# A change to a kernel

A Trainium2 kernel in Tile. Each change is traced through the code before it is run; then its result is given, and at the end why.

## The inputs

From the reference program:

~~~python
D_MODEL = 1024
BATCH = 1
SEQ = 2048
DEPTH = 1
DEC_BATCH = 1
DEC_SEQ = 256
PAST_LEN = 128
D_PLE = 256
CHUNK = 64
N_DIR = 2
EPS = 1e-6
GLA_HEADS = 4
GLA_KEY = D_MODEL // 2
GLA_VAL = D_MODEL
GLA_DK = GLA_KEY // GLA_HEADS
GLA_DV = GLA_VAL // GLA_HEADS
GLA_RANK = 16
GLA_TAU = 16.0
SSD_WIDTH = D_MODEL
SSD_HEADDIM = 64
SSD_HEADS = SSD_WIDTH // SSD_HEADDIM
SSD_GROUPS = 4
SSD_HPG = SSD_HEADS // SSD_GROUPS
SSD_STATE = 128
SSD_CONV = 5
SSD_XBC = SSD_WIDTH + 2 * SSD_GROUPS * SSD_STATE
MIX_WIDTH = GLA_VAL + SSD_WIDTH
SPLIT_SIZES = (GLA_KEY, GLA_KEY, GLA_VAL, GLA_VAL, N_DIR * GLA_RANK,
               SSD_WIDTH, SSD_XBC, N_DIR * SSD_HEADS)
IN_WIDTH = (2 * GLA_KEY + 2 * GLA_VAL + N_DIR * GLA_RANK
            + SSD_WIDTH + SSD_XBC + N_DIR * SSD_HEADS)
kernel_name = "hybrid_gla_ssd_parallel_encoder"
_drawn_inputs = setup_inputs
def setup_inputs(seed: int = 0) -> dict:
    key = jax.random.key(seed)
    ks = jax.random.split(key, 24)
    nrm = jax.random.normal
    f32 = jnp.float32
    dt0 = jnp.exp(jax.random.uniform(ks[12], (DEPTH, N_DIR, SSD_HEADS), f32,
                                     float(np.log(1e-3)), float(np.log(1e-1))))
    return {
        "x_prompt": nrm(ks[0], (BATCH, SEQ, D_MODEL), f32),
        "x_sample": nrm(ks[1], (DEC_BATCH, DEC_SEQ, D_MODEL), f32),
        "p_prompt": nrm(ks[2], (DEPTH, BATCH, SEQ, D_PLE), f32),
        "p_sample": nrm(ks[3], (DEPTH, DEC_BATCH, DEC_SEQ, D_PLE), f32),
        "norm_g": 1.0 + 0.02 * nrm(ks[4], (DEPTH, D_MODEL), f32),
        "w_in": nrm(ks[5], (DEPTH, D_MODEL, IN_WIDTH), f32) * D_MODEL ** -0.5,
        "w_gla_gate": nrm(ks[6], (DEPTH, N_DIR, GLA_RANK, GLA_KEY), f32) * GLA_RANK ** -0.5,
        "b_gla_gate": 0.1 * nrm(ks[7], (DEPTH, N_DIR, GLA_KEY), f32),
        "gla_onorm_g": 1.0 + 0.02 * nrm(ks[8], (DEPTH, GLA_DV), f32),
        "conv_w": nrm(ks[9], (DEPTH, SSD_CONV, SSD_XBC), f32) * SSD_CONV ** -0.5,
        "conv_b": 0.02 * nrm(ks[10], (DEPTH, SSD_XBC), f32),
        "dt_bias": dt0 + jnp.log(-jnp.expm1(-dt0)),
        "a_log": jnp.log(jax.random.uniform(ks[11], (DEPTH, N_DIR, SSD_HEADS), f32, 1.0, 16.0)),
        "d_skip": 1.0 + 0.1 * nrm(ks[13], (DEPTH, SSD_HEADS), f32),
        "ssd_norm_g": 1.0 + 0.02 * nrm(ks[14], (DEPTH, SSD_WIDTH), f32),
        "w_out": nrm(ks[15], (DEPTH, MIX_WIDTH, D_MODEL), f32) * MIX_WIDTH ** -0.5,
        "w_ple_gate": nrm(ks[16], (DEPTH, D_MODEL, D_MODEL), f32) * D_MODEL ** -0.5,
        "w_ple_proj": nrm(ks[17], (DEPTH, D_PLE, D_MODEL), f32) * D_PLE ** -0.5,
        "ple_norm_g": 1.0 + 0.02 * nrm(ks[18], (DEPTH, D_MODEL), f32),
        "final_norm_g": 1.0 + 0.02 * nrm(ks[19], (D_MODEL,), f32),
    }
def setup_inputs(seed=0):
    import zlib
    import numpy as np
    out = dict(_drawn_inputs(seed))
    spreads = {}
    factors = {'norm_g': 2.942,
     'b_gla_gate': 4.23,
     'gla_onorm_g': 23.759,
     'conv_b': 20.976,
     'ssd_norm_g': 42.888,
     'ple_norm_g': 200.0,
     'final_norm_g': 22.763,
     'd_skip': 63.655}
    for name, (base, spread) in spreads.items():
        noise = np.random.default_rng([zlib.crc32(name.encode()), seed]).standard_normal(out[name].shape)
        drawn = base * np.exp(spread * noise) if base else spread * noise
        out[name] = __import__('jax').numpy.asarray(drawn.astype(out[name].dtype))
    for name, factor in factors.items():
        out[name] = (out[name] * factor).astype(out[name].dtype)
    return out
~~~

## The kernel

This version passes the check below. Parts that the changes do not touch are left out, as marked.

~~~python
import math
from contextlib import ExitStack
import concourse.bass as bass
import concourse.tile as tile
from concourse import mybir
from concourse._compat import with_exitstack
F32 = mybir.dt.float32
F32R = mybir.dt.float32r
AF = mybir.ActivationFunctionType
ALU = mybir.AluOpType
PSUM = bass.MemoryType.PSUM
DRAM = bass.MemoryType.DRAM
P = 128
T = 256
C = 128
NBP, NBS = 8, 1
# ... lines 17 to 22 stand in the diff
QS = 128 ** -0.5
CLAMP = -40.0 * TAU
@with_exitstack
def hybrid(ctx, tc, xT, pT, wsec, wsmall, wlast, wproj, wgate, bgate, norm_g, gla_g,
           conv_w, conv_b, dt_bias, a_log, d_skip, ssd_g, ple_g, fin_g, levels, out):
    nc = tc.nc
    ve, sc, po, te, sy = nc.vector, nc.scalar, nc.gpsimd, nc.tensor, nc.sync
    const = ctx.enter_context(tc.tile_pool(name="const", bufs=1))
    dram = ctx.enter_context(tc.tile_pool(name="scratch", bufs=1, space=DRAM))
# ... lines 32 to 34 left out
    banks = {"pj": 4, "p1": 3, "p2": 1}
    def bank(tag, shape, name):
        return pp.tile(shape, F32, name=name, tag=tag, bufs=banks[tag])
    uD = [dram.tile([P, KT, T], F32, name=f"uD{b}") for b in range(NB)]
    lrD = [dram.tile([96, T], F32, name=f"lrD{b}") for b in range(NB)]
    fbD = [dram.tile([32, T], F32, name=f"fbD{b}") for b in range(NB)]
    tmD = [dram.tile([P, 4, 48], F32, name=f"tmD{b}") for b in range(NB)]
    ebD = [dram.tile([32, T], F32, name=f"ebD{b}") for b in range(NB)]
    mixD = [dram.tile([8, P, 2, T], F32, name=f"mixD{b}") for b in range(NB)]
    ssD = [dram.tile([8, 1, T], F32, name=f"ssD{b}") for b in range(NB)]
    rD = [dram.tile([NH, T], F32, name=f"rD{b}") for b in range(NB)]
    zD = [dram.tile([P, 2, T], F32, name=f"zD{b}") for b in range(NB)]
    UD = [[dram.tile([P, 2, T], F32, name=f"UD{b}_{q}") for q in range(2)] for b in range(NB)]
    SbD = [dram.tile([2, P, T], F32, name=f"SbD{b}") for b in range(NB)]
    hD = [dram.tile([P, KT, T], F32, name=f"hD{b}") for b in range(NB)]
    h1D = [dram.tile([P, KT, T], F32, name=f"h1D{b}") for b in range(NB)]
    ident = const.tile([P, P], F32, name="ident")
    po.memset(ident, 0.0)
    po.affine_select(out=ident, in_=ident, compare_op=ALU.not_equal, fill=1.0, base=0,
# ... lines 54 to 56 left out
    po.memset(mask, 1.0)
    ve.tensor_copy(one, mask[:, 0, 0:1])
    ones = one.to_broadcast([P, P])
    po.memset(mask, 0.0)
    po.affine_select(out=mask[:, 0, :], in_=mask[:, 0, :], compare_op=ALU.is_gt, fill=1.0, base=0,
                     pattern=[[-1, C]], channel_multiplier=1)
    po.affine_select(out=mask[:, 1, :], in_=mask[:, 1, :], compare_op=ALU.is_ge, fill=1.0, base=0,
# ... lines 64 to 89 left out
    dtb = vec("dtb", dt_bias, [32, 1])
# ... lines 91 to 96 left out
    po.affine_select(out=dirm[:, 0:1], in_=dirm[:, 0:1], compare_op=ALU.is_ge, fill=0.0, base=15,
                     pattern=[[0, 1]], channel_multiplier=-1)
    po.affine_select(out=dirm[:, 1:2], in_=dirm[:, 1:2], compare_op=ALU.is_ge, fill=0.0, base=-16,
                     pattern=[[0, 1]], channel_multiplier=1)
# ... lines 101 to 113 left out
            hi, lo = (wpool.tile([P, 4, T], F32R, name=f"w{q}_{tag}_{kh}", tag=f"w{q}", bufs=8) for q in "hl")
# ... lines 115 to 120 left out
    def load_u(src, name, hi_eng):
        u = new_u(name)
        for kh in range(2):
            raw = upool.tile([P, 4, T], F32, name=f"{name}_r{kh}", tag="uraw", bufs=2)
            sy.dma_start(raw, src[:, 4 * kh:4 * kh + 4, :])
            split(raw, u[kh][0], u[kh][1], hi_eng, po)
        return u
# ... lines 128 to 137 left out
    def total(ps, x, tag, name, hi_eng, lo_eng):
        hl = tmp(tag, [P, 2, T], name, F32R)
        hi, lo = hl[:, 0, :], hl[:, 1, :]
        split(x, hi, lo, hi_eng, lo_eng)
        te.matmul(ps, lhsT=ones, rhs=hi, start=True, stop=False)
        te.matmul(ps, lhsT=ones, rhs=lo, start=False, stop=True)
# ... lines 144 to 151 left out
    def proj_f(w, u, name):
        ps = bank("pj", [P, 2, T], name)
        mm3_bank(ps, lambda f: wcols(w, f), lambda f: ucols(u))
        return ps
    def proj_t(w, u, name):
        ps = bank("pj", [P, 2, T], name)
# ... lines 158 to 160 left out
        sc.activation(r, ss, AF.Ln, bias=e[:, 0:1], scale=1.0 / n)
        sc.activation(r, r, AF.Exp, scale=-0.5)
    def seq_edges(b):
        return b in (0, NBP), b in (NBP - 1, NB - 1)
    with ExitStack() as mctx:
        mp = mctx.enter_context(tc.tile_pool(name="mix", bufs=1))
        bufs = {"t4k": 2, "dk": 6, "tm": 2, "zo": 4, "eb": 2, "mx": 7, "q1": 3, "lr": 2, "y1": 10, "qd": 10, "ac": 12,
                "Us": 1, "Ul": 2, "S1": 2, "S2": 2, "xr": 2, "xc": 2, "ad": 3, "wg": 1, "tot": 3, "hl": 1}
        def tmp(tag, shape, name, dt=F32):
            return mp.tile(shape, dt, name=name, tag=tag, bufs=bufs[tag])
# ... lines 171 to 173 left out
        for q in ("h", "l"):
            wsm.append(tmp("mx", [P, KT, 64], f"wsm_{q}", F32R))
        split(raw, wsm[0], wsm[1], ve, ve)
        def prep_load(b):
            if b % 2 == 0:
                xs = [tmp("xr", [P, 4, T], f"p{b}x{kh}") for kh in range(2)]
                for kh in range(2):
                    sy.dma_start(xs[kh], xT[b][:, 4 * kh:4 * kh + 4, :])
                return [xs[n // 2][:, 2 * (n % 2):2 * (n % 2) + 2, :] for n in range(4)]
            xs = [tmp("zo", [P, 2, T], f"p{b}x{n}") for n in range(4)]
# ... lines 184 to 190 stand in the diff
                sq = tmp("t4k", [P, 2, 2, T], f"{nm}sq{kh}")
                for n in range(2):
                    sc.activation(sq[:, n], xs[2 * kh + n], AF.Square)
                eng.tensor_tensor(sq[:, 0], sq[:, 0], sq[:, 1], ALU.add)
# ... lines 195 to 202 stand in the diff
            u = new_u(nm + "u")
            for n, x in enumerate(xs):
                for f in range(2):
                    ve.scalar_tensor_tensor(x[:, f, :], x[:, f, :], g_in[:, 2 * n + f:2 * n + f + 1], r, ALU.mult,
                                            ALU.mult)
                sy.dma_start(uD[b][:, 2 * n:2 * n + 2, :], x)
                k = slice(2 * (n % 2), 2 * (n % 2) + 2)
                split(x, u[n // 2][0][:, k], u[n // 2][1][:, k], sc, (ve, po)[n // 2])
            return u
        def prep_small(b, u):
            nm = f"g{b}"
            ps = bank("pj", [64, T], nm + "ps")
            mm3(ps, lambda k: (wsm[0][:, k, :], wsm[1][:, k, :]), ucols(u))
            lr = tmp("lr", [96, T], nm + "lr", F32R)
            sc.activation(lr[32:64], ps[32:64], AF.Copy)
# ... lines 218 to 229 stand in the diff
            ve.scalar_tensor_tensor(ed, xd, 0.0, ed, ALU.max, ALU.add)
            st = tmp("q1", [96, T], nm + "st")
            po.tensor_copy(st[32:64], ed)
            ad = xd
            ve.tensor_scalar(ad, ed, aneg[:, 0:1], None, ALU.mult)
            for c in range(2):
                cs = slice(c * C, (c + 1) * C)
                ve.tensor_tensor_scan(fw[:, cs], ad[:, cs], zero[0:32], 0.0, ALU.add, ALU.add)
                rev = lambda t: bass.AP(t.tensor, t[:, c * C + C - 1:c * C + C].offset, [list(t.ap[0]), [-1, C]])
                ve.tensor_tensor_scan(rev(tl), rev(ad), zero[0:32], 0.0, ALU.add, ALU.add)
            ve.tensor_scalar(tl, tl, dirm[:, 1:2], None, ALU.mult)
            ve.scalar_tensor_tensor(st[0:32], fw, dirm[:, 0:1], tl, ALU.mult, ALU.add)
            sy.dma_start(fbD[b], st[0:32])
            for c in range(2):
                cs = slice(c * C, (c + 1) * C)
                sc.activation(tl[:, cs], st[0:32, cs], AF.Exp, scale=-1.0, bias=fw[:, c * C + C - 1:c * C + C])
            ve.tensor_tensor(st[64:96], tl, ed, ALU.mult)
            ex = fw
            sc.activation(ex, st[0:32], AF.Exp)
            sy.dma_start(ebD[b], ex)
            pt = bank("p2", [P, 2, 96], nm + "pt")
            for c in range(2):
                te.transpose(pt[:, c, :], st[:, c * C:(c + 1) * C], ident[0:96, 0:96])
            tm = tmp("q1", [P, 4, 48], nm + "tm")
            for c in range(2):
# ... lines 255 to 260 stand in the diff
                self.d1 = i % 2
                self.y1, self.qd, self.ac = {}, {}, {}
                self.S = {0: None, 1: None}
                self.E, self.xr, self.xc = {}, {}, {}
                self.ms = self.h if self.kind == "g" else NH + self.h
                self.order = list(range(NB)) if self.d1 == 0 else list(range(NB - 1, -1, -1))
        def chunks(d):
            return (0, 1) if d == 0 else (1, 0)
        def fresh(d, b, c):
            first, last = seq_edges(b)
            return (first and c == 0) if d == 0 else (last and c == 1)
# ... lines 272 to 276 left out
        def state_step(s, d, b, c, a, U, nm, eng):
            old = None if fresh(d, b, c) else s.S[d]
            S = tmp("S1" if d == s.d1 else "S2", [P, T], nm)
            if old is None:
                copy(eng, S, U)
            elif s.kind == "g":
                ve.scalar_tensor_tensor(S, old, a, U, ALU.mult, ALU.add)
            else:
                eng.tensor_tensor(S.rearrange("p (r e) -> p r e", e=64), old.rearrange("p (r e) -> p r e", e=64),
                                  a.unsqueeze(2).to_broadcast([P, 4, 64]), ALU.mult)
                eng.tensor_tensor(S, S, U, ALU.add)
            s.S[d] = S
        def chunk_sums(cm, la, bound, op):
            for c in range(2):
                cs = slice(c * C, (c + 1) * C)
                ve.tensor_tensor_scan(cm[:, 0, cs], la[:, 0, cs], bound, 0.0, ALU.add, op)
                rev = lambda t: bass.AP(t.tensor, t[:, 1, c * C + C - 1:c * C + C].offset, [list(t.ap[0]), [-1, C]])
                ve.tensor_tensor_scan(rev(cm), rev(la), bound, 0.0, ALU.add, op)
        def gate_weights(h, nm):
            raw = tmp("q1", [96, 2, P], nm + "wgr")
            po.memset(raw, 0.0)
# ... lines 298 to 300 left out
            wg = tmp("wg", [96, 2, P], nm + "wg", F32R)
            ve.tensor_copy(wg, raw)
            ve.tensor_tensor(wg[64:96], raw[64:96], wg[64:96].bitcast(F32), ALU.subtract)
            return wg
        def load_lr(b, nm):
            lr = tmp("lr", [96, T], nm, F32R)
# ... lines 307 to 320 left out
        def gla_decay(s, b, wg, lr):
            nm = f"s{s.i}b{b}d"
            m, e = log_decay(nm, wg, lr, bg[:, s.h])
            cm = e
            chunk_sums(cm, m, floor, ALU.max)
            ve.tensor_tensor(fmin, fmin, cm[:, 0, C - 1::C], ALU.min)
            ve.tensor_tensor(fmin, fmin, cm[:, 1, 0::C], ALU.min)
            E = tmp("dk", [P, 2, T], nm + "E")
            sc.activation(E, cm, AF.Exp, scale=1.0 / TAU)
            sc.activation(m, cm, AF.Exp, scale=-1.0 / TAU)
            s.E[b] = (E, m)
        def gla_qk(s, b, pq):
            nm = f"s{s.i}b{b}q"
            d1, d2 = s.d1, 1 - s.d1
            storage(s, b)
            E, En = s.E[b]
            q1 = tmp("q1", [P, T], nm + "q1")
            qt = {d1: q1, d2: s.qd[b]}
# ... lines 339 to 347 left out
            for c in range(2):
                ve.tensor_copy(s.ac[b][:, c, 0:1], acol(d2, c))
                ve.tensor_copy(s.ac[b][:, c, 1:2], acol(d1, c))
            s.E[b] = (qt, q1, kt, kh)
        def gla_first(s, b, v):
            d1, d2 = s.d1, 1 - s.d1
            nm = f"s{s.i}b{b}f"
            qt, q1, kt, kh = s.E.pop(b)
            pa = bank("p1", [P, 2, 2, C], nm + "pa")
            for c in range(2):
                for d in range(2):
                    cs = slice(c * C, (c + 1) * C)
                    te.matmul(pa[:, c, d, :], lhsT=kt[:, d, cs], rhs=qt[d][:, cs], start=True, stop=True,
                              skip_group_check=True)
            am = tmp("mx", [P, 2, 2, C], nm + "am")
            ve.tensor_tensor(am, pa, mask.unsqueeze(1).to_broadcast([P, 2, 2, C]), ALU.mult)
            att = am[:, :, 0, :]
            po.tensor_tensor(att, am[:, :, 0, :], am[:, :, 1, :], ALU.add)
            pt = bank("p1", [P, 2, 2, C], nm + "pt")
            for d in range(2):
                for c in range(2):
# ... lines 369 to 374 stand in the diff
                cs = slice(c * C, (c + 1) * C)
                pu = bank("p1", [P, 2, T], f"{nm}pu{c}")
                for d in (d1, d2):
                    te.matmul(pu[:, d, :], lhsT=kT[:, d, c, :], rhs=v[:, c, :], start=True, stop=True,
                              skip_group_check=True)
                inter = not fresh(d1, b, c)
                for f in range(2):
                    te.matmul(py[:, c, f, :], lhsT=v[:, c, f * P:(f + 1) * P], rhs=att[:, c, :], start=True,
                              stop=not inter, skip_group_check=True)
                    if inter:
                        te.matmul(py[:, c, f, :], lhsT=s.S[d1][:, f * P:(f + 1) * P], rhs=q1[:, cs], start=False,
                                  stop=True, skip_group_check=True)
                state_step(s, d1, b, c, s.ac[b][:, c, 1:2], pu[:, d1, :], f"{nm}S{c}", ve)
                sc.activation(U[:, c, :], pu[:, d2, :], AF.Copy)
            sc.activation(s.y1[b], py, AF.Copy)
            sy.dma_start(UD[b][s.i % 2], U)
        def ssd_raw(s, b, j, ps):
            if j == 0:
                s.xr[b] = tmp("xr", [P, 4, T + 4], f"xr{s.i}_{b}")
            xr, js = s.xr[b], slice(2 * j, 2 * j + 2)
            sc.activation(xr[:, js, 2:T + 2], ps, AF.Copy)
            first, last = seq_edges(b)
            if first:
                po.memset(xr[:, js, 0:2], 0.0)
            if last:
                po.memset(xr[:, js, T + 2:T + 4], 0.0)
# ... lines 401 to 406 left out
        def ssd_conv(s, b, j):
# ... lines 408 to 414 left out
            for f, t in enumerate(tiles):
                x = xr[:, 2 * j + f]
                sc.activation(cc[:, f, :], x[:, 0:T], AF.Identity, scale=cw[:, t, 0:1], bias=cb[:, t:t + 1])
                sc.activation(c4[:, f, :], x[:, 4:T + 4], AF.Copy, scale=cw[:, t, 4:5])
            for f, t in enumerate(tiles):
                for k in range(1, 4):
                    ve.scalar_tensor_tensor(cc[:, f, :], xr[:, 2 * j + f, k:k + T], cw[:, t, k:k + 1], cc[:, f, :],
                                            ALU.mult, ALU.add)
            po.tensor_tensor(cc, cc, c4, ALU.add)
            th = c4
            sc.activation(th, cc, AF.Tanh)
            if j == 0:
                xc = s.xc[b] = tmp("xc", [P, 3, T], nm + "xc")
                ve.scalar_tensor_tensor(xc[:, 0:2], th, 1.0, cc, ALU.add, ALU.mult)
                y1 = s.y1[b].rearrange("p c f i -> p f c i")
                for f in range(2):
                    ve.tensor_scalar(y1[:, f], xc[:, f, :].rearrange("p (c i) -> p c i", c=2),
                                     dsk[:, 2 * g + f:2 * g + f + 1], None, ALU.mult)
            else:
# ... lines 434 to 440 stand in the diff
            for hh in range(2):
                sy.dma_start(t[64 * hh:64 * hh + 64],
                             bass.AP(src.tensor, src.offset + (16 * d + 4 * g + hh) * T, [[0, 64], [2 * T, 2], [1, T]]))
            return t
        def ssd_first(s, b, xc):
            d1, d2, g = s.d1, 1 - s.d1, s.h
            nm = f"s{s.i}b{b}f"
            Bf, Cf = xc[:, 2, :], s.qd[b]
            pb = bank("p1", [P, 2, 2, C], nm + "pb")
            pcb, pbt = pb[:, 0], pb[:, 1]
            pxt = bank("p1", [P, 2, 2, C], nm + "pxt")
            for c in range(2):
                cs = slice(c * C, (c + 1) * C)
                te.matmul(pcb[:, c, :], lhsT=Bf[:, cs], rhs=Cf[:, cs], start=True, stop=True, skip_group_check=True)
            for c in range(2):
                cs = slice(c * C, (c + 1) * C)
                for f in range(2):
                    te.transpose(pxt[:, c, f, :], xc[:, f, cs], ident)
# ... lines 459 to 462 left out
            xt = tmp("mx", [P, 2, T], nm + "xt")
            sc.activation(xt, pxt.rearrange("p c f e -> p c (f e)"), AF.Copy)
            tm = tmp("tm", [P, 2, 3, 2, 4], nm + "tm")
            sy.dma_start(tm.rearrange("p c k d r -> p (c k d r)"), tmD[b][:, g, :])
            xh = []
            for d in range(2):
                t = tmp("mx", [P, 2, T], f"{nm}xh{d}")
# ... lines 470 to 473 left out
                xh.append(t)
            bt = tmp("q1", [P, 2, C], nm + "bt")
            sc.activation(bt, pbt, AF.Copy)
            src = fbD[b]
            ad = tmp("ad", [P, 2, 2, 4], nm + "ad")
            Gs = {}
            for c in chunks(s.d1):
                fb = tmp("t4k", [P, 2, 4, C], f"{nm}fb{c}")
# ... lines 482 to 484 left out
                sc.activation(ad[:, 0, c, :], fb[:, 0, :, C - 1], AF.Exp)
                sc.activation(ad[:, 1, c, :], fb[:, 1, :, 0], AF.Exp)
# ... lines 487 to 489 left out
                po.tensor_tensor(sg, sg, cum, ALU.subtract)
# ... lines 491 to 494 left out
                G = tmp("mx", [P, 4, C], f"{nm}G{c}")
                for r in range(4):
                    sc.activation(G[:, r, :], cbm[:, c, 1, :], AF.Copy, scale=col(1, 1, r))
                    ve.scalar_tensor_tensor(G[:, r, :], cbm[:, c, 0, :], col(1, 0, r), G[:, r, :], ALU.mult, ALU.add)
# ... lines 499 to 504 stand in the diff
                pi = bank("p1", [P, 2, 2, C], nm + "pi")
                e1 = ebc(d1, g, b, nm + "e1")
            U = tmp("Us", [P, 2, T], nm + "U")
            for c in chunks(d1):
                cs = slice(c * C, (c + 1) * C)
                pu = bank("p1", [P, 2, T], f"{nm}pu{c}")
                for d in (d1, d2):
                    te.matmul(pu[:, d, :], lhsT=bt[:, c, :], rhs=xh[d][:, c, :], start=True, stop=True,
                              skip_group_check=True)
                for r in range(4):
                    te.matmul(py[64 * (r % 2):64 * (r % 2) + 64, c, r // 2, :], lhsT=xt[:, c, 64 * r:64 * r + 64],
                              rhs=Gs[c][:, r, :], start=True, stop=True, skip_group_check=True)
                if not fresh(d1, b, c):
                    for f in range(2):
                        te.matmul(pi[:, c, f, :], lhsT=s.S[d1][:, f * P:(f + 1) * P], rhs=Cf[:, cs], start=True,
                                  stop=True, skip_group_check=True)
                state_step(s, d1, b, c, ad[:, d1, c, :], pu[:, d1, :], f"{nm}S{c}", ve)
                sc.activation(U[:, c, :], pu[:, d2, :], AF.Copy)
            sy.dma_start(UD[b][s.i % 2], U)
            y1 = s.y1[b]
            for c in range(2):
                if not fresh(d1, b, c):
                    t = e1.rearrange("p f (c i) -> p c f i", c=2)[:, c]
                    ve.tensor_tensor(t, pi[:, c], t, ALU.mult)
                    po.tensor_tensor(y1[:, c], y1[:, c], t, ALU.add)
            ve.tensor_tensor(y1, py, y1, ALU.add)
        def second_loads(s, b):
            nm = f"s{s.i}b{b}l"
            U = tmp("Ul", [P, 2, T], nm + "U")
            sy.dma_start(U, UD[b][s.i % 2])
            return U, ebc(1 - s.d1, s.h, b, nm + "e2") if s.kind == "s" else None
        def second(s, b, zz, U, e2):
            d2 = 1 - s.d1
            nm = f"s{s.i}b{b}l"
            pf = bank("p2", [P, 2, 2, C], nm + "pf")
            o = tmp("zo", [P, 2, T], nm + "o")
            ov = o.rearrange("p f (c i) -> p c f i", c=2)
            y1 = s.y1.pop(b)
            for c in chunks(d2):
                cs = slice(c * C, (c + 1) * C)
                if not fresh(d2, b, c):
                    for f in range(2):
                        te.matmul(pf[:, c, f, :], lhsT=s.S[d2][:, f * P:(f + 1) * P], rhs=s.qd[b][:, cs], start=True,
                                  stop=True, skip_group_check=True)
                a = s.ac[b][:, c, 0:1] if s.kind == "g" else s.ac[b][:, c, :]
                if fresh(d2, b, c):
                    s.S[d2] = U[:, c, :]
                else:
                    state_step(s, d2, b, c, a, U[:, c, :], f"{nm}S{c}", po)
                if fresh(d2, b, c):
                    po.tensor_copy(ov[:, c], y1[:, c])
                elif s.kind == "g":
                    ve.tensor_tensor(ov[:, c], pf[:, c], y1[:, c], ALU.add)
                else:
# ... lines 559 to 565 stand in the diff
            sc.activation(o, o if kind == "g" else w, AF.Square)
# ... lines 567 to 575 stand in the diff
            ve.scalar_tensor_tensor(zz, zz, 1.0, pz, ALU.add, ALU.mult)
            return zz
        def rows(dst, src):
            for h in range(dst.shape[1]):
                sy.dma_start(dst[:, h, :], bass.AP(src.tensor, src.offset + h * T, [[0, P], [1, T]]))
        def mix_block(b, half, r, name):
            u = new_u(name)
            for kh in range(2):
# ... lines 584 to 590 left out
                split(raw, u[kh][0], u[kh][1], sc, po)
            return u
        def gla_mix(b, nm):
            rc = tmp("lr", [NH, T], nm + "rc")
            sy.dma_start(rc, ssD[b][0:NH, 0])
            rstd(rc, rc, 256.0, eps[0:NH])
            sy.dma_start(rD[b], rc)
            r = [tmp("zo", [P, 2, T], f"{nm}r{j}") for j in range(2)]
            for j in range(2):
# ... lines 600 to 606 stand in the diff
            return pairs[n]
# ... lines 608 to 614 stand in the diff
            prev, nxt = secs[i - 1] if i else None, secs[i + 1] if i < 7 else None
            hi_eng = ve if s.kind == "g" else sc
            for n, _ in need(i):
# ... lines 618 to 666 stand in the diff
                        wg = gate_weights(nxt.h, f"s{i + 1}")
                elif n == NB // 2:
                    wo.append(load_w(wlast[0], "oa0"))
                if last and s.kind == "s" and nxt is not None:
                    lrs = [load_lr(b2, f"s{i + 1}b{b2}lr") for b2 in nxt.order[:2]]
                    gla_decay(nxt, nxt.order[0], wg, lrs.pop(0))
                u = u2
                if i > 0 and not last:
                    ld = ld2
        def exact_att(nm, att, q, k, cm, cs, lv):
            pa = bank("p1", [P, C], nm + "pd")
            te.matmul(pa, lhsT=k[:, cs], rhs=q[:, cs], start=True, stop=True)
            ve.tensor_tensor(att, pa, ident, ALU.mult)
            B = C // 2
            for l in range(7):
                n = C // (2 * B)
                ex = tmp("q1", [P, 2, C], f"{nm}ex{l}")
# ... lines 684 to 694 left out
                pa = bank("p1", [P, C], f"{nm}pa{l}")
                te.matmul(pa, lhsT=ex[:, 1], rhs=ex[:, 0], start=True, stop=True)
                am = tmp("q1", [P, C], f"{nm}am{l}")
                ve.tensor_tensor(am, pa, lv[:, l, :], ALU.mult)
                ve.tensor_tensor(att, att, am, ALU.add)
                B //= 2
        def gla_exact(h):
            nm = "x"
            w = {}
            for n, key in enumerate(("qk", "v", "z")):
                w[key] = []
                for kh in range(2):
# ... lines 707 to 710 left out
                    w[key].append(t)
            lv = tmp("t4k", [P, 7, C], nm + "lv")
            sy.dma_start(lv, levels)
            wg = gate_weights(h, nm)
# ... lines 715 to 741 left out
            def update(b, c, d, cm, k, v, S, tag):
# ... lines 743 to 752 left out
                kT = tmp("q1", [P, C], n + "kT")
# ... lines 754 to 759 left out
            def state0(n):
                S = tmp("S1", [P, T], n)
                ve.memset(S, 0.0)
                return S
            for b in range(NB - 1, -1, -1):
                u = load(b, "a")
                pk, v = kv(b, u, "a")
                k = tmp("q1", [P, T], f"{nm}ak{b}")
                sc.activation(k, pk[:, 1, :], AF.Copy)
                cm = decays(b, "a")
                for c in (1, 0):
                    if fresh(1, b, c):
                        S = state0(f"{nm}aS0{b}")
                    sy.dma_start(SbD[b][c], S)
                    S = update(b, c, 1, cm, k, v, S, "a")
            for b in range(NB):
# ... lines 776 to 778 left out
                pz = bank("pj", [P, 2, T], f"{nm}pz{b}")
                for f in range(2):
                    px_f(pz[:, f, :], "z", f, u)
                zz = gate_z(pz, f"{nm}z{b}", "zo")
                qk = tmp("mx", [P, 2, T], f"{nm}qk{b}")
                sc.activation(qk[:, 0, :], pq[:, 0, :], AF.Copy, scale=QS)
                sc.activation(qk[:, 1, :], pq[:, 1, :], AF.Copy)
# ... lines 786 to 791 left out
                for c in range(2):
                    cs = slice(c * C, (c + 1) * C)
                    if fresh(0, b, c):
                        S = state0(f"{nm}bS0{b}")
                    Sb = tmp("Ul", [P, T], f"{nm}Sb{b}{c}")
                    sy.dma_start(Sb, SbD[b][c])
                    att = tmp("q1", [P, C], f"{nm}att{b}{c}")
                    exact_att(f"{nm}{b}{c}", att, q, k, cm, cs, lv)
                    py = bank("p1", [P, 2, C], f"{nm}py{b}{c}")
                    for f in range(2):
                        fs = slice(f * P, (f + 1) * P)
                        te.matmul(py[:, f, :], lhsT=v[:, c, fs], rhs=att, start=True, stop=False, skip_group_check=True)
                        te.matmul(py[:, f, :], lhsT=S[:, fs], rhs=qt[:, 0, cs], start=False, stop=False,
                                  skip_group_check=True)
                        te.matmul(py[:, f, :], lhsT=Sb[:, fs], rhs=qt[:, 1, cs], start=False, stop=True,
# ... lines 807 to 813 stand in the diff
                rows(rs[j], ssD[b][NH + 2 * j:NH + 2 * j + 2, 0])
            po.tensor_tensor(rs[0], rs[0], rs[1], ALU.add)
            r = rs[0][:, 0, :]
            po.tensor_tensor(r, r, rs[0][:, 1, :], ALU.add)
            rstd(r, r, 1024.0, eps4)
            return mix_block(b, 1, lambda k: r, nm + "m")
        def full_rstd(acc, nm):
            ps = bank("p1", [P, T], nm + "ps")
            x, y = acc[:, 0, :], acc[:, 1, :]
            ve.tensor_tensor(x, x, y, ALU.add)
            total(ps, x, "hl", nm + "hl", ve, ve)
            r = tmp("q1", [P, T], nm + "r")
            rstd(ps, r, 1024.0, eps)
            return r
        def embed(b, wp, nm):
# ... lines 829 to 836 left out
            for n in range(4):
                sy.dma_start(h[n], hD[b][:, 2 * n:2 * n + 2, :])
                k = slice(2 * (n % 2), 2 * (n % 2) + 2)
                split(h[n], uh[n // 2][0][:, k], uh[n // 2][1][:, k], ve, po)
            e, acc = [], tmp("xc", [P, 2, T], nm + "acc")
            for n in range(4):
                ps = bank("p1", [P, 2, T], f"{nm}pe{n}")
# ... lines 844 to 846 left out
                e.append(tmp("mx", [P, 2, T], f"{nm}e{n}"))
                for f in range(2):
                    sc.activation(e[n][:, f, :], ps[:, f, :], AF.Copy, scale=g_ple[:, 2 * n + f:2 * n + f + 1])
                sq = acc if n == 0 else tmp("zo", [P, 2, T], f"{nm}sq{n}")
                sc.activation(sq, ps, AF.Square)
                if n:
                    po.tensor_tensor(acc, acc, sq, ALU.add)
# ... lines 854 to 857 left out
        def output(nm, wo, u, first):
            s = secs[-1]
            wo2, wg = [], []
            for b in range(NB - 1, -1, -1):
                u2 = gla_mix(b - 1, f"{nm}a{b - 1}") if b else ssd_mix(0, f"{nm}b0")
# ... lines 863 to 869 stand in the diff
                        wo2.append(load_w(wlast[4 + m], f"{nm}ob{m}"))
                if first:
# ... lines 872 to 878 stand in the diff
                if b + 1 < NB:
                    u2 = ssd_mix(b + 1, f"{nm}b{b + 1}")
                else:
                    nxt = embed(0, wp, f"{nm}l0")
# ... lines 883 to 889 stand in the diff
                        wg.append(load_w(wlast[8 + m], f"{nm}g{m}"))
                if b == NB // 2:
                    for j in range(2):
                        raw = upool.tile([P, 2, 512], F32, name=f"{nm}wpr{j}", tag="uraw", bufs=2)
                        sy.dma_start(raw, wproj[:, :, 512 * j:512 * j + 512])
                        split(raw, wp[0][j], wp[1][j], sc, ve)
                u = u2
            for b in range(NB):
                h, uh, e = nxt
                eng = po if b + 1 < NB else ve
                if b + 1 < NB:
                    nxt = embed(b + 1, wp, f"{nm}l{b + 1}")
                t = f"{nm}l{b}"
                acc2 = tmp("Ul", [P, 2, T], t + "acc2")
                for m in range(4):
                    ps = proj_f(wg[m], uh, f"{t}pg{m}")
                    th = tmp("dk", [P, 2, T], f"{t}th{m}")
                    sc.activation(th, ps, AF.Tanh, scale=0.5)
                    ve.scalar_tensor_tensor(e[m], th, 1.0, e[m], ALU.add, ALU.mult)
                    eng.tensor_tensor(h[m], h[m], e[m], ALU.add)
                    sq = acc2 if m == 0 else tmp("dk", [P, 2, T], f"{t}sr{m}")
                    sc.activation(sq, h[m], AF.Square)
                    if m:
                        eng.tensor_tensor(acc2, acc2, sq, ALU.add)
                    for f in range(2):
                        sc.activation(h[m][:, f, :], h[m][:, f, :], AF.Copy, scale=g_fin[:, 2 * m + f:2 * m + f + 1])
# ... lines 916 to 921 left out
        pn = bank("p1", [1, 2], "pn")
# ... lines 923 to 925 left out
        ve.tensor_tensor(cnt[:, 0:1], cnt[:, 0:1], cnt[:, 1:2], ALU.add)
# ... lines 927 to 933 left out
def _layout(inputs):
# ... lines 935 to 948 left out
    q, k, v, zg, lr, zs, xbc, dt = [w[:, offs[n]:offs[n + 1]] for n in range(8)]
# ... lines 950 to 975 left out
def _build(shapes):
    import concourse.bacc as _bacc
    nc = _bacc.Bacc("TRN2", target_bir_lowering=False, num_devices=1)
    args = [nc.dram_tensor(n, s, F32, kind="ExternalInput").ap() for n, s in shapes.items()]
    args.append(nc.dram_tensor("out", (NB, P, KT, T), F32, kind="ExternalOutput").ap())
# ... lines 981 to 991 left out
~~~

## The check

Each version is built for the chip and then run in the instruction-level simulator with its race detector on. The run must end, and the outputs must be finite and agree with the reference within bounds. A version can fail by a data race, a semaphore race, a deadlock, NaN or inf, wrong values, a read of memory that it has not written, or a refusal by the build. The simulator fills memory that was never written with NaN and refuses most reads of bytes that still belong to an earlier tile. Tile gives a tile its slot at its first write; tiles of one tag take their slots in the order in which the code first writes them, while other ready work may be reordered; a deadlock over slots is found when the kernel is built.

## Change 1, to the kernel above

~~~diff
--- before.py
+++ after.py
@@ -17,6 +17,7 @@
 NB = NBP + NBS
 NT = NB * T
 KT = 8
+QMAX = 2
 NH = 4
 EPS = 1e-6
 TAU = 16.0
@@ -184,7 +185,7 @@
             for n in range(4):
                 sy.dma_start(xs[n], xT[b][:, 2 * n:2 * n + 2, :])
             return xs
-        def prep(b, xs):
+        def prep_sums(b, xs):
             nm = f"p{b}"
             sqs = []
             for kh, eng in enumerate((po, ve)):
@@ -195,8 +196,11 @@
                 sqs.append(sq)
             sums = tmp("xc", [P, 2, T], nm + "s")
             ve.tensor_tensor(sums, sqs[0][:, 0], sqs[1][:, 0], ALU.add)
+            ve.tensor_tensor(sums[:, 0, :], sums[:, 0, :], sums[:, 1, :], ALU.add)
+            return sums
+        def prep_u(b, xs, sums):
+            nm = f"p{b}"
             s, r = sums[:, 0, :], sums[:, 1, :]
-            ve.tensor_tensor(s, s, r, ALU.add)
             ps = bank("p2", [P, T], nm + "ps")
             total(ps, s, "hl", nm + "hl", ve, ve)
             rstd(ps, r, 1024.0, eps)
@@ -218,12 +222,12 @@
             sc.activation(lr[64:96], ps[32:64], AF.Copy)
             ve.tensor_tensor(lr[0:32], ps[32:64], lr[32:64].bitcast(F32), ALU.subtract)
             sy.dma_start(lrD[b], lr.bitcast(F32))
-            return lr, ps
-        def prep_dt(b, ps):
+            dts = tmp("t4k", [32, 4, T], f"t{b}dt")
+            ve.tensor_scalar(dts[:, 0, :], ps[0:32], dtb[:, 0:1], None, ALU.add)
+            return lr, dts
+        def prep_dt(b, dts):
             nm = f"t{b}"
-            dts = tmp("t4k", [32, 4, T], nm + "dt")
             xd, ed, fw, tl = (dts[:, k, :] for k in range(4))
-            ve.tensor_scalar(xd, ps[0:32], dtb[:, 0:1], None, ALU.add)
             sc.activation(ed, xd, AF.Abs)
             sc.activation(ed, ed, AF.Exp, scale=-1.0)
             sc.activation(ed, ed, AF.Ln, bias=1.0)
@@ -255,6 +259,12 @@
                 ve.tensor_copy(tm[:, :, 24 * c:24 * c + 24].rearrange("p g (k r) -> p k g r", r=4),
                                pt[:, c, :].rearrange("p (k g r) -> p k g r", g=4, r=4))
             sy.dma_start(tmD[b], tm)
+        queue = []
+        def behind(n):
+            if n:
+                queue.pop(0)()
+                if len(queue) > QMAX:
+                    queue.pop(0)()
         class Sec:
             def __init__(self, i):
                 self.i, self.kind, self.h = i, "gs"[i % 2], i // 2
@@ -369,6 +379,10 @@
                     te.transpose(pt[:, d, c, :], kh[:, d, c * C:(c + 1) * C], ident)
             kT = kh.rearrange("p d (c k) -> p d c k", c=2)
             sc.activation(kT, pt, AF.Copy)
+            queue.insert(0, lambda: gla_first2(s, b, v, att, kT, q1))
+        def gla_first2(s, b, v, att, kT, q1):
+            d1, d2 = s.d1, 1 - s.d1
+            nm = f"s{s.i}b{b}f"
             py = bank("p1", [P, 2, 2, C], nm + "py")
             U = tmp("Us", [P, 2, T], nm + "U")
             for c in chunks(d1):
@@ -434,7 +448,7 @@
                 xc = s.xc.pop(b)
                 ve.scalar_tensor_tensor(xc[:, 2, :], th[:, 0, :], 1.0, cc[:, 0, :], ALU.add, ALU.mult)
                 ve.scalar_tensor_tensor(s.qd[b], th[:, 1, :], 1.0, cc[:, 1, :], ALU.add, ALU.mult)
-                ssd_first(s, b, xc)
+                queue.append(lambda: ssd_first(s, b, xc))
         def ebc(d, g, b, nm):
             t = tmp("eb", [P, 2, T], nm)
             src = ebD[b]
@@ -499,6 +513,10 @@
                 po.tensor_tensor(G, G, sg, ALU.mult)
                 Gs[c] = G
             ve.tensor_copy(s.ac[b], ad[:, 1 - s.d1])
+            queue.insert(0, lambda: ssd_first2(s, b, Cf, ad, xt, xh, bt, Gs))
+        def ssd_first2(s, b, Cf, ad, xt, xh, bt, Gs):
+            d1, d2, g = s.d1, 1 - s.d1, s.h
+            nm = f"s{s.i}b{b}f"
             py = bank("p1", [P, 2, 2, C], nm + "py")
             pi = None
             if not all(fresh(d1, b, c) for c in range(2)):
@@ -559,7 +577,7 @@
                     ve.tensor_tensor(ov[:, c], pf[:, c], e2.rearrange("p f (c i) -> p c f i", c=2)[:, c], ALU.mult)
                     po.tensor_tensor(ov[:, c], ov[:, c], y1[:, c], ALU.add)
             emit(s.kind, b, s.ms, o, zz, pf)
-        def emit(kind, b, ms, o, zz, ps):
+        def emit(kind, b, ms, o, zz, ps, later=True):
             w = zz
             po.tensor_tensor(w, o, zz, ALU.mult)
             sy.dma_start(mixD[b][ms], w)
@@ -567,9 +585,14 @@
             sq, row = o[:, 0, :], o[0:1, 1, :]
             po.tensor_tensor(sq, sq, o[:, 1, :], ALU.add)
             ps = ps[:, 0].rearrange("p f i -> p (f i)")
-            total(ps, sq, "hl", f"e{kind}{b}_{ms}hl", sc, po)
-            sc.activation(row, ps[0:1, :], AF.Copy)
-            sy.dma_start(ssD[b][ms], row)
+            def finish():
+                total(ps, sq, "hl", f"e{kind}{b}_{ms}hl", sc, po)
+                sc.activation(row, ps[0:1, :], AF.Copy)
+                sy.dma_start(ssD[b][ms], row)
+            if later:
+                queue.insert(0, finish)
+            else:
+                finish()
         def gate_z(pz, nm, tag):
             zz = tmp(tag, [P, 2, T], nm + "zz")
             sc.activation(zz, pz, AF.Tanh, scale=0.5)
@@ -600,7 +623,7 @@
                 rows(r[j], rD[b][2 * j:2 * j + 2])
             return mix_block(b, 0, lambda k: r[k // 4][:, k // 2 % 2, :], nm + "m")
         pairs, wo = {}, []
-        need = lambda i: [(3 * i - 1, "z")] * (i > 0) + [(3 * i, "a"), (3 * i + 1, "b")] + [(23, "y")] * (i == 0)
+        need = lambda i: [(3 * i, "a"), (3 * i + 1, "b"), (3 * i - 1, "z") if i else (23, "y")]
         def get_w(n):
             if n not in pairs:
                 pairs[n] = load_w(wsec[n], f"n{n}")
@@ -608,7 +631,8 @@
         secs = [Sec(i) for i in range(8)]
         sc.preload_act_table_set("natural_log_exp_and_others")
         with tc.high_priority():
-            u = prep(0, prep_load(0))
+            xs = prep_load(0)
+            u = prep_u(0, xs, prep_sums(0, xs))
         xs = prep_load(1)
         wg = gate_weights(0, "s0")
         for i, s in enumerate(secs):
@@ -618,49 +642,61 @@
                 get_w(n)
             if i > 0:
                 ld = second_loads(prev, s.order[0])
+            else:
+                lr, pdt = prep_small(0, u)
+                gla_decay(s, 0, wg, lr)
+                prep_dt(0, pdt)
             for n, b in enumerate(s.order):
                 last = n == NB - 1
-                if i == 0:
-                    lr, pdt = prep_small(b, u)
-                    gla_decay(s, b, wg, lr)
-                    u2 = load_u(uD[nxt.order[0]], "u0n", hi_eng) if last else prep(b + 1, xs)
-                    if b + 2 < NB:
-                        xs = prep_load(b + 2)
+                if i == 0 and not last:
+                    sums = prep_sums(b + 1, xs)
                 elif not last:
                     b2 = s.order[n + 1]
                     ld2 = second_loads(prev, b2)
                     if s.kind == "g" and n + 2 < NB:
                         lrs.append(load_lr(s.order[n + 2], f"s{i}b{s.order[n + 2]}lr"))
                     u2 = load_u(uD[b2], f"u{i}_{b2}", hi_eng)
-                    if s.kind == "g":
-                        gla_decay(s, b2, wg, lrs.pop(0))
                 elif nxt is not None:
                     u2 = load_u(uD[nxt.order[0]], f"u{i}n", hi_eng)
                 else:
                     u2 = gla_mix(NB - 1, "fa8")
                 for g, (wn, what) in enumerate(need(i)):
-                    w = get_w(wn)
+                    w, late = get_w(wn), len(queue)
                     if what in "zy":
                         zz = gate_z(proj_f(w, u, f"p{what}{i}_{b}"), f"{what}{i}_{b}", "zo" if what == "z" else "eb")
+                        behind(late)
                         if what == "z":
-                            second(prev, b, zz, *ld)
+                            queue.append(lambda a=(prev, b, zz, *ld): second(*a))
                         else:
                             sy.dma_start(zD[b], zz)
                     elif s.kind == "g" and what == "a":
                         gla_qk(s, b, proj_f(w, u, f"pq{i}_{b}"))
+                        behind(late)
                     elif s.kind == "g":
                         v = tmp("xr" if i else "mx", [P, 2, T], f"v{i}_{b}")
                         sc.activation(v, proj_t(w, u, f"pv{i}_{b}"), AF.Copy)
-                        gla_first(s, b, v)
+                        behind(late)
+                        queue.append(lambda a=(s, b, v): gla_first(*a))
                     else:
                         ssd_raw(s, b, 0 if what == "a" else 1, proj_f(w, u, f"px{what}{i}_{b}"))
+                        behind(late)
+                    if i == 0 and not last:
+                        if g == 0:
+                            u2 = prep_u(b + 1, xs, sums)
+                            if b + 2 < NB:
+                                xs = prep_load(b + 2)
+                        elif g == 1:
+                            lr, pdt = prep_small(b + 1, u2)
+                        else:
+                            gla_decay(s, b + 1, wg, lr)
+                            prep_dt(b + 1, pdt)
+                    elif g == 1 and s.kind == "g" and not last:
+                        gla_decay(s, b2, wg, lrs.pop(0))
                     if last and nxt is not None:
                         for m, _ in [m for m in need(i + 1) if m[0] not in pairs][:1]:
                             get_w(m)
                     elif last:
                         wo.append(load_w(wlast[g + 1], f"oa{g + 1}"))
-                if i == 0:
-                    prep_dt(b, pdt)
                 if n == NB // 2 and i < 7:
                     get_w(need(i + 1)[0][0])
                     if s.kind == "s":
@@ -807,7 +843,7 @@
                                   skip_group_check=True)
                     sc.activation(o[:, :, cs], py, AF.Copy)
                     S = update(b, c, 0, cm, k, v, S, "b")
-                emit("g", b, h, o, zz, bank("p2", [P, 2, 2, C], f"{nm}ps{b}"))
+                emit("g", b, h, o, zz, bank("p2", [P, 2, 2, C], f"{nm}ps{b}"), False)
         def ssd_mix(b, nm):
             rs = [tmp("zo", [P, 2, T], f"{nm}r{j}") for j in range(2)]
             for j in range(2):
@@ -863,7 +899,9 @@
                 for m in range(4):
                     x = tmp("dk", [P, 2, T], f"{nm}x{b}_{m}")
                     sy.dma_start(x, xT[b][:, 2 * m:2 * m + 2, :])
+                    late = len(queue)
                     ps = proj_f(wo[m], u, f"{nm}oa{b}_{m}")
+                    behind(late)
                     ve.tensor_tensor(x, ps, x, ALU.add)
                     sy.dma_start(h1D[b][:, 2 * m:2 * m + 2, :], x)
                     if b == 0:
@@ -872,7 +910,7 @@
                     bb = NB - 1 - b
                     zz = tmp("zo", [P, 2, T], f"{nm}zz{bb}")
                     sy.dma_start(zz, zD[bb])
-                    second(s, bb, zz, *second_loads(s, bb))
+                    queue.append(lambda a=(s, bb, zz, *second_loads(s, bb)): second(*a))
                 u = u2
             wp = [[tmp("xr" if q == 0 else "t4k", [P, 2, 512], f"{nm}wp{q}{j}", F32R) for j in range(2)] for q in range(2)]
             for b in range(NB):
@@ -883,7 +921,9 @@
                 for m in range(4):
                     h = tmp("dk", [P, 2, T], f"{nm}h{b}_{m}")
                     sy.dma_start(h, h1D[b][:, 2 * m:2 * m + 2, :])
+                    late = len(queue)
                     ps = proj_f(wo2[m], u, f"{nm}ob{b}_{m}")
+                    behind(late)
                     ve.tensor_tensor(h, ps, h, ALU.add)
                     sy.dma_start(hD[b][:, 2 * m:2 * m + 2, :], h)
                     if b == NB - 1:
~~~

### Trace

1. Hunks in order.
 - `QMAX = 2`: a new constant.
 - `prep` splits into `prep_sums` (tags t4k, xc) and `prep_u` (bank p2, tag hl).
 - `prep_small` now allocates `dts` (t4k) and adds `dtb`. `prep_dt` takes `dts` in place of the pj bank.
 - `queue` and `behind(n)` are new: Python-time deferral of emitted code.
 - `gla_first` ends at kT. The rest is `gla_first2` (p1, Us, S1, y1, DRAM `UD[b][s.i % 2]`), put at the queue's front.
 - `ssd_conv` appends `ssd_first`, and that inserts `ssd_first2`.
 - `emit` defers `finish` (p2 bank, hl, `ssD`), except for the exact path, which passes False.
 - `need` puts z last.
 - The main loop is reordered. `second` is queued in the sections and in `output`; `behind` calls are added in `output`.

2. `prep_sums`/`prep_u`. Does `sums[:, 0]` still hold the total of both halves before `total` reads it? `ve.tensor_tensor(sums[:, 0, :], sums[:, 0, :], sums[:, 1, :], ALU.add)` does the add removed from the second function. `r = sums[:, 1, :]` is then free to be overwritten by `rstd`. Values are unchanged.

3. `dts`. `ve.tensor_scalar(dts[:, 0, :], ps[0:32], dtb[:, 0:1], None, ALU.add)` is VectorE with one PSUM tensor input, which is legal. `prep_dt` names the same plane `xd` and reads it first through `sc.activation(ed, xd, AF.Abs)`. The written bytes precede the read. For t4k with two slots: `prep_sums(b+1)` writes two squares at the head of block b and both are consumed by the `sums` add; `dts` follows at g = 1 and is finished at g = 2. Between them `behind` runs only `gla_first`, whose printed lines take p1 and mx. No cycle appears; the body of `log_decay` is left out.

4. Queue, section 0 (kind g, `order` = 0..8), needs (0,"a"), (1,"b"), (23,"y").
 - Block 0: g0 has late 0, so `behind` does nothing. g1 has late 0, then appends `gla_first(0)`: length 1. g2 has late 1, so `gla_first(0)` is popped; it inserts `gla_first2(0)`: length 1, not above `QMAX`.
 - Block 1: g0 has late 1. `gla_qk(1)` is emitted, then `gla_first2(0)` runs and the queue is empty. g1 appends, g2 leaves `[gla_first2(1)]`.
 - Block 4 repeats this, leaving `[gla_first2(4)]`.
 - Block 8 (last): g0 runs `gla_first2(7)`; g1 appends `gla_first(8)`; g2 runs it and leaves `[gla_first2(8)]`.
 So section 0 ends with one item of its last block not yet emitted.

5. Are q1 slots a problem in that overlap? q1 has three. `q1(b)` lives from block b's g0 to block b+1's g0, and `st` and `tm` of `prep_dt(b+1)` come in between. `q1(b+1)` can take the slot of `st`, which ends at the transposes and the `fbD` DMA. Even if it had to wait for `q1(b)`, `gla_first2(b)`, which holds the readers, needs only p1, Us, S1 and y1 tiles, none placed behind `q1(b+1)`. No cycle is shown by the printed lines; lines 339 to 347 are left out.

6. What consumes block 8's result first? `gla_first2` ends with `sy.dma_start(UD[b][s.i % 2], U)`, so `UD[8][0]` is written only by that queued item. Section 1 opens with `if i > 0: ld = second_loads(prev, s.order[0])`. For i = 1, `d1 = 1`, so `order` is `list(range(NB - 1, -1, -1))` = 8, 7, …, 0, and `order[0]` is 8. `prev` is `secs[0]`. The load is `sy.dma_start(U, UD[b][s.i % 2])` with b = 8 and s.i = 0: `UD[8][0]`.

7. Could the queue be emptied between the two? After block 8's g2 the printed statements are `get_w`, `load_w` and `load_lr`/`gla_decay` tests, then `prev, nxt`, `hi_eng` and `get_w` for section 1. None calls `behind`. The next call is at g0 of section 1's first block, after `ld` has been emitted. So in program order the load of `UD[8][0]` stands before its only write so far.

8. Could dependency tracking restore the order? Dependencies follow the traced accesses, so a read traced before a write becomes at most write-after-read: it makes the store wait for the load, never the reverse. `UD` tiles are distinct names `UD{b}_{q}`, and no earlier section has written `UD[8][0]`. The load therefore touches DRAM scratch that nothing has written, on every schedule.

9. Is the loaded value used? `second(prev, 8, zz, U, None)` does `s.S[d2] = U[:, c, :]` for the fresh chunk 1 and `state_step` for chunk 0. So the unwritten bytes seed the whole backward state of head 0.

10. Remaining places. Section boundary 1 to 2 has the same shape: `second_loads(secs[1], 0)` reads `UD[0][1]`, while `ssd_conv` has only appended `ssd_first` for the last blocks. From section 2 on, the q planes hold an older section's data, which would be stale values. Inside a section, `second_loads(prev, b2)` for later blocks follows the drain at g0 and is in order. `emit` keeps its bank p2 until `finish`, which is inserted at the front, so in the sections that printed queue order admits no other p2 allocation from the queue before it.

11. Weighing. The first fault is the hoisted load of `UD[8][0]` at the head of section 1, before `gla_first2(8)` is emitted; it is certain and does not depend on timing. The stale loads of later sections come after it. The forecast is a read of never-written scratch memory. NaN spreading from that fill is the nearest alternative name for the same fault.

Verdict before the run: it reads memory that it has not written, or goes out of bounds (chance of passing: 4 in 100).

### Result

The version produced NaN or inf.

~~~text
NonfiniteError: UD8_0_166 has 65536 nan elements, 100%
~~~

## Trying a fix

Steps 4, 6 and 7 hold: `UD8_0_166` is `UD[8][0]`, loaded whole before the queued `gla_first2` writes it, hence 100% NaN. After SSD sections, the first block's `ld2` likely reads early too. Emptying the queue before `ld` covers both; a later `ld` alone would not.

~~~diff
--- before.py
+++ after.py
@@ -642,4 +642,6 @@
                 get_w(n)
             if i > 0:
+                while queue:
+                    queue.pop(0)()
                 ld = second_loads(prev, s.order[0])
             else:
~~~

Every `UD` store of `prev` is now emitted before the first loads that need it, and `while` also runs the items that popped ones insert. Inside sections and in `output` the deferral stays; its loads follow their stores. The risk is a changed first-write order for q1, mx and eb at the boundaries after SSD sections, though it resembles the passing kernel's. A race or slot deadlock in left-out lines remains possible. Chance of passing: 80 in 100.

The patched version passed the check.

The run confirms the cause at `UD[8][0]`; the patched version was not run on a chip. The patch cures the fault: queued stores come before both `ld` and `ld2`. It gives up the deferral at the seven section boundaries. At the first of them the queue holds only `gla_first2` of block 8; at the six later ones `second` and the `finish` that it inserts, which those loads do not need, are emitted as well. The try's reading of `ld2` after SSD sections rests on left-out lines. The passing run does not prove it. No further place to mend shows in the printed code.

## Why change 1 failed

The rule comes from the code: a tile must be written, in the order in which the kernel writes its instructions, before it is loaded. Before the change `gla_first` ran in line through its store, `sy.dma_start(UD[b][s.i % 2], U)`, and that protected the load at the head of the next section.

A chip would be harmed: the load would take whatever the DRAM scratch held, and the late store would only wait behind that load.

The trace in hindsight. The forecast was right in its cause and tile; the message reports it as NaN, the name that step 11 kept as its alternative. Steps 6 to 8 decided it.

Step 9 is false: "seed the whole backward state of head 0". `seq_edges` gives last for block 7 as well as 8, so `fresh(1, 7, 1)` restarts the state, and the bytes reach block 8 only.

Step 10 is false where it says that later loads follow "the drain at g0". The load of `UD[7][0]` stands at the head of section 1's first block, before g0; it is safe because section 0's block 8 stored it at g = 0.

Steps 3 and 5 rested partly on left-out lines; that the version ran shows that the build found no slot deadlock. The second fault, at the boundary from section 1 to 2, also rested on left-out lines, and no run showed it alone; the patched version empties the queue there too.

To carry over. When a change defers emission of a store through a queue, list every load of that buffer and run the queue by hand across the loop's last trip and the next section's first statements, since a load emitted ahead of its store reads old or unwritten bytes.
